# A change to a kernel

A Trainium2 kernel in raw Bass. Each change is traced through the code before it is run; then its result is given, and at the end why.

## The inputs

From the reference program:

~~~python
D_MODEL = 1024
BATCH = 1
SEQ = 512
DEPTH = 2
MEM_LEN = 256
N_MIXERS = 2
N_A = (DEPTH + N_MIXERS - 1) // N_MIXERS
N_B = DEPTH // N_MIXERS
ROPE_THETA = 10000.0
NORM_EPS = 1e-6
DA_HEADS = D_MODEL // 128
DA_QK_DIM = 64
DA_V_DIM = 2 * DA_QK_DIM
DA_Q_BLOCK = 128
DB_PAIRS = ((128, 1), (512, 4), (2048, 16))
DB_SLOTS = 8
DB_HEAD_DIM = 128
DB_Q_BLOCK = 64
XA_HEADS = 4
XA_HEAD_DIM = D_MODEL // XA_HEADS
D_FF = 4 * D_MODEL
kernel_name = 'hybrid_diff_dilated_encoder'
_drawn_inputs = setup_inputs
def setup_inputs(seed: int = 0) -> dict:
    key = jax.random.key(seed)
    ks = jax.random.split(key, 24)
    def gain(k, shape):
        return 1.0 + 0.05 * jax.random.normal(k, shape, jnp.float32)
    def weight(k, shape, fan_in):
        return jax.random.normal(k, shape, jnp.float32) * (fan_in ** -0.5)
    D = D_MODEL
    da_w = DA_HEADS * DA_V_DIM
    db_w = len(DB_PAIRS) * DB_SLOTS * DB_HEAD_DIM
    xa_w = XA_HEADS * XA_HEAD_DIM
    x = jax.random.normal(ks[0], (BATCH, SEQ, D), jnp.float32)
    mem = jax.random.normal(ks[1], (BATCH, MEM_LEN, D), jnp.float32)
    positions = (jnp.arange(SEQ, dtype=jnp.int32)[None, :]
                 + jax.random.randint(ks[2], (BATCH, 1), 0, 1024, dtype=jnp.int32))
    return {
        'x': x,
        'mem': mem,
        'positions': positions,
        'mix_pre_g': gain(ks[3], (DEPTH, D)),
        'mix_post_g': gain(ks[4], (DEPTH, D)),
        'da_w_qkv': weight(ks[5], (N_A, D, 3 * da_w), D),
        'da_lambda': 0.1 * jax.random.normal(ks[6], (N_A, 4, DA_QK_DIM), jnp.float32),
        'da_subln_g': gain(ks[7], (N_A, DA_V_DIM)),
        'da_w_o': weight(ks[8], (N_A, da_w, D), da_w),
        'db_w_qkv': weight(ks[9], (N_B, D, 3 * db_w), D),
        'db_w_o': weight(ks[10], (N_B, DB_SLOTS * DB_HEAD_DIM, D), DB_SLOTS * DB_HEAD_DIM),
        'xa_pre_g': gain(ks[11], (DEPTH, D)),
        'mem_g': gain(ks[12], (DEPTH, D)),
        'xa_wq': weight(ks[13], (DEPTH, D, xa_w), D),
        'xa_wkv': weight(ks[14], (DEPTH, D, 2 * xa_w), D),
        'xa_wo': weight(ks[15], (DEPTH, xa_w, D), xa_w),
        'xa_post_g': gain(ks[16], (DEPTH, D)),
        'ffn_pre_g': gain(ks[17], (DEPTH, D)),
        'w_up': weight(ks[18], (DEPTH, D, D_FF), D),
        'w_down': weight(ks[19], (DEPTH, D_FF, D), D_FF),
        'ffn_post_g': gain(ks[20], (DEPTH, D)),
    }
def setup_inputs(seed=0):
    import zlib
    import numpy as np
    out = dict(_drawn_inputs(seed))
    spreads = {}
    factors = {}
    for name, (base, spread) in spreads.items():
        noise = np.random.default_rng([zlib.crc32(name.encode()), seed]).standard_normal(out[name].shape)
        drawn = base * np.exp(spread * noise) if base else spread * noise
        out[name] = __import__('jax').numpy.asarray(drawn.astype(out[name].dtype))
    for name, factor in factors.items():
        out[name] = (out[name] * factor).astype(out[name].dtype)
    return out
~~~

## The kernel

This version passes the check below. Parts that the changes do not touch are left out, as marked.

~~~python
import math
from contextlib import ExitStack
import numpy as np
import concourse.bass as bass
from concourse import mybir
D = 1024
S = 512
MEM = 256
P = 128
KT = D // P
NB = 512
EPS = 1e-6
# ... lines 13 to 15 left out
GROUPS, DB_DH = 3, 128
HALF = 4
DIL = 4
RADIUS = 64
XA_HEADS, XA_DH = 4, 256
XB = XA_DH // P
FF = 4 * D
CHUNKS = FF // D
# ... lines 24 to 48 left out
UNITS, TOTAL_UNITS = numbered(
    ["qkv0", "o0", "kv0", "xq0", "xo0", "ff0", "qkv1a", "qkv1b", "o1", "kv1", "xq1", "xo1", "ff1"],
    [6, 2, 4, 2, 2, 2 * CHUNKS + 2, 3 * GROUPS, 3 * GROUPS, 2, 4, 2, 2, 2 * CHUNKS + 2])
SPLIT_NAMES = ["pre0", "o0", "mem0", "xpre0", "xo0", "fpre0", "ff0", "pre1", "o1", "mem1", "xpre1", "xo1",
               "fpre1", "ff1"]
SPLITS, _ = numbered(SPLIT_NAMES, [KT * CHUNKS if n.startswith("ff") else KT for n in SPLIT_NAMES])
STAGED_NAMES = [n for n in SPLIT_NAMES if n[:2] in ("me", "ff")]
STAGED, _ = numbered(STAGED_NAMES, [KT * CHUNKS if n.startswith("ff") else KT for n in STAGED_NAMES])
STAT_NAMES = ["pre0", "mem0", "mix0", "xpre0", "xa0", "fpre0", "ff0",
              "pre1", "mix1", "xpre1", "xa1", "fpre1", "ff1"]
STATS, _ = numbered(STAT_NAMES, [1] * len(STAT_NAMES))
# ... lines 60 to 92 left out
    before = sum(POOLED[n] - 1 for n in STAT_NAMES[:STATS[name]] if (n in SUMMED_BY_DVE) == (name in SUMMED_BY_DVE))
# ... lines 94 to 96 left out
def banks_out(u, m, ii=0, nb=4):
    return ii * 4 + (4 * (u // 2) + (m + 1) * (4 // nb))
# ... lines 99 to 106 left out
def build(nc, x, mem, positions, gains, consts, lam, subln_g, da_w_qkv, da_w_o, db_w_qkv, db_w_o,
# ... lines 108 to 114 left out
    with ExitStack() as ctx:
        def sb(name, shape, dt=f32, scope=ctx):
            return scope.enter_context(nc.sbuf_tensor(name, shape, dt))
        def sem(name):
            return ctx.enter_context(nc.semaphore(name))
# ... lines 120 to 130 left out
        stage = sb("stage", [P, 2, S])
# ... lines 132 to 142 left out
        rstd_mem = sb("rstd_mem", [P, MEM])
        rstd_cols = sb("rstd_cols", [P, 2 * DIL])
        small = sb("small", [P, 2, 8])
        with ExitStack() as scope:
            e_sb = sb("e_sb", [P, 3, 1024], scope=scope)
            pT_sb = sb("pT_sb", [P, 2, S], scope=scope)
        with ExitStack() as scope:
            el_sb = sb("el_sb", [P, 3, S], scope=scope)
            near_sb = sb("near_sb", [P, 2, 2 * P], scope=scope)
# ... lines 152 to 158 stand in the diff
            k0 = sb("k0", [P, DA_HEADS, S], scope=scope)
            v0 = sb("v0", [P, S // P, D], scope=scope)
        with ExitStack() as scope:
            q1 = sb("q1", [P, GROUPS, HALF, S], scope=scope)
# ... lines 163 to 175 stand in the diff
            t_hi = sb("t_hi", [P, 4, HALF, S // 2], f32r, scope=scope)
            t_lo = sb("t_lo", [P, 4, HALF, S // 2], f32r, scope=scope)
            angles_sb = sb("angles_sb", [P, 4, S], scope=scope)
        ps = ctx.enter_context(nc.psum_tensor("ps", [P, 8, NB], f32))
# ... lines 180 to 182 left out
        def mixed_temp(b, n):
            row, at = sums_at[b % 2][n]
            return row[:, at:at + QUARTER].rearrange("p (t c) -> p t c", t=HALF)
# ... lines 186 to 207 left out
        bank_done = sem("bank_done")
        bank_out = [sem("bank_out0"), sem("bank_out1")]
# ... lines 210 to 238 left out
        first_read = sem("first_read")
        product_joined = sem("product_joined")
        hidden_relu = sem("hidden_relu")
        folded_base = sem("folded_base")
# ... lines 243 to 248 stand in the diff
        sub_ln = sem("sub_ln")
        sub_rstd = sem("sub_rstd")
        sub_y = sem("sub_y")
        cols_done = sem("cols_done")
# ... lines 253 to 267 left out
        class Attention:
            def __init__(self, name, heads, blocks, dilated=False, narrow=False, first_bank=0):
                self.heads, self.steps, self.blocks = heads, S // P, blocks
                self.first_bank, self.turned_bank = first_bank, 4 - first_bank
                self.narrow = narrow
                self.dilated = dilated
# ... lines 274 to 280 stand in the diff
                self.probs = sem(name + "_probs")
                self.mid = sem(name + "_mid")
# ... lines 283 to 288 stand in the diff
                return ps[:, self.turned_bank + n % 2, b * P:(b + 1) * P]
            def turned_all(self, n):
                return ps[:, self.turned_bank + n % 2, 0:self.blocks * P]
            def score_bank(self, t):
                return self.first_bank + 2 * (t % 2)
            def out_bank(self, h):
                return self.turned_bank + 2 + h % 2
            def narrow_scores(self, t):
                return ps[:, t % 2, 0:MEM]
            def cross_bank(self, k):
                return (6 if k // XB % 2 else 2) + k % XB
# ... lines 300 to 305 stand in the diff
        def wait_loaded(engine, k):
            for n, (first, end) in enumerate(X_LOADS):
                if first <= k < end:
                    engine.wait_ge(x_loaded[n], 16)
        def half_bank(u, m, n):
# ... lines 311 to 319 left out
        def _(sp):
# ... lines 321 to 355 left out
            def after_attention(layer, att):
# ... lines 357 to 359 left out
                if layer == 1:
                    sp.wait_ge(att.weighed, att.n)
# ... lines 362 to 406 left out
        def _(pool):
# ... lines 408 to 424 left out
            def build_masks():
                steps = 0
# ... lines 427 to 548 left out
        def _(act):
# ... lines 550 to 606 left out
            def unit(u, bank=None, ii=0, nb=4, between=None, done=2,
                     second=2, tables_of=None, first_steps=None, after=None, next_block=None):
                for j in range(2):
                    if 2 + j >= done:
                        heads_of(4 * u + 2 + j, ii, mixed=after)
                    if between:
                        between(j)
                for m in range(5):
                    if m == 0 and next_block is not None:
                        for i in range(PRODUCTS - 1):
                            mixed_head(next_block, i, ii, after_unit=u)
                    elif m == 0 and u + 1 < TOTAL_UNITS:
                        heads_of(4 * u + 4, ii)
                    if m == 0 and tables_of is not None:
                        sines(tables_of)
                    if m == second and next_block is None and u + 1 < TOTAL_UNITS:
                        heads_of(4 * u + 5, ii)
                    if m == 4 and next_block is not None:
                        mixed_head(next_block, PRODUCTS - 1, ii, after_unit=u)
                    if first_steps and m < first_steps[2]:
                        attention(first_steps[0], first_steps[1], m)
                    if bank and m < nb:
                        bank(m)
                    if between and m in (1, 3):
                        between(2 + m // 2)
            def copies(u, dst, nb=4, width=NB, scale=None, squares_at=None, between=None, second=2, first_steps=None):
# ... lines 633 to 640 left out
            def root(name, dst=rstd):
                n, width = STATS[name], dst.shape[-1]
                act.wait_ge(stat_done, n + 1)
                nc.scalar.activation(dst[:, :], ps[:, stat_bank(name), 0:width], ACT.Ln,
                                     bias=eps[:, 0:1], scale=1.0 / D).then_inc(ln_done, 1)
                act.wait_ge(ln_done, n + 1)
                nc.scalar.activation(dst[:, :], dst[:, :], ACT.Exp, scale=-0.5).then_inc(rstd_ready, 1)
# ... lines 648 to 658 left out
            def root_front(name):
                b = BOUNDARIES[name]
                act.wait_ge(stat_front, b + 1)
                nc.scalar.activation(rstd[:, FRONT], half_stat(name, 0), ACT.Ln,
                                     bias=eps[:, 0:1], scale=1.0 / D).then_inc(ln_front, 1)
                act.wait_ge(ln_front, b + 1)
                nc.scalar.activation(rstd[:, FRONT], rstd[:, FRONT], ACT.Exp, scale=-0.5).then_inc(rstd_front, 1)
            def root_back(name):
                n = STATS[name]
                act.wait_ge(stat_done, n + 1)
                nc.scalar.activation(rstd[:, BACK], half_stat(name, 1), ACT.Ln,
                                     bias=eps[:, 0:1], scale=1.0 / D).then_inc(ln_done, 1)
# ... lines 671 to 701 left out
            def copy_columns(first_unit, n):
                act.wait_ge(cols_done, n)
                nc.scalar.activation(rstd_cols[:, :], ps[:, 4 * (first_unit % 2), 0:2 * DIL],
                                     ACT.Copy).then_inc(cols_read, 1)
                act.wait_ge(cols_read, n)
            def sines(layer):
                source = angles_sb if layer else y_sb
                act.wait_ge(angles, 2 * layer + 1)
                s = C_SIGN1 if layer else C_SIGN0
                nc.scalar.activation(sin_sb[:, 0, :], source[:, 2, :], ACT.Sin, scale=cst[:, s:s + 1]).then_inc(tables, 1)
                act.wait_ge(angles, 2 * layer + 2)
                nc.scalar.activation(cos_sb[:, 0, :], source[:, 3, :], ACT.Sin).then_inc(tables, 1)
                nc.scalar.preload_act_table_set("natural_log_exp_and_others")
            def attention(a, exp, started, *events):
                for t in range(started, a.n + max(e[0] for e in events) + 1 if events else started + 1):
                    if t < a.n:
                        act.wait_ge(a.taken, t + 1)
                        if t > a.lag:
                            act.wait_ge(a.turned, t - a.lag)
                        exp(a, t)
# ... lines 722 to 731 stand in the diff
                    for after, event in events:
                        h, off = divmod(t - after, a.steps)
                        if off == 0 and 1 <= h <= a.heads:
                            event(a, h - 1)
            def turned_dilated(a, n):
                bank = a.turned_all(n)
                nc.scalar.activation(near_sb[:, n % 2, :], bank[:, 0:2 * P], ACT.Copy).then_inc(a.pT, 1)
                h, t = divmod(n, a.steps)
                for g in range(2):
                    nc.scalar.activation(tile_of(far_sb[:, h % 2, g, :], t), tile_columns(bank[:, (2 + g) * P:(3 + g) * P], t),
                                         ACT.Copy).then_inc(a.pT, 1)
# ... lines 743 to 751 left out
            def exp_cross(a, t):
# ... lines 753 to 764 left out
            def dilated_to_y(a, h):
                act.wait_ge(a.weighed, a.steps * (h + 1))
                nc.scalar.activation(by_token(y_sb[:, h, :]), by_column(ps[:, a.out_bank(h), :]),
                                     ACT.Copy).then_inc(a.o_out, 1)
            def dilated_split(a, h):
                act.wait_ge(a.weighed, a.steps * (h + 1))
                nc.scalar.activation(by_token(act_hi[:, HALF + h, :]), by_column(ps[:, a.out_bank(h), :]),
                                     ACT.Copy).then_inc(hi_ready, 1)
            def first_half_split(k):
                def event(a, h):
                    if h == 0:
                        act.wait_ge(att_l[0].o_out, k + 1)
                        nc.scalar.activation(act_hi[:, k, :], y_sb[:, k, :], ACT.Copy).then_inc(hi_ready, 1)
                return event
            def diff_out(a, h):
                act.wait_ge(a.weighed, a.steps * (h + 1))
                if h >= 2:
                    act.wait_ge(sub_stat, h - 1)
                nc.scalar.activation(stage[:, h % 2, :], ps[:, att_d.out_bank(h), :], ACT.Square).then_inc(sub_sq, 1)
                nc.scalar.activation(y_sb[:, h, :], ps[:, att_d.out_bank(h), :], ACT.Copy).then_inc(a.o_out, 1)
# ... lines 785 to 826 left out
            for n in range(2):
                copies(u + 4 + n, lambda m, n=n: v0[:, m, n * NB:(n + 1) * NB],
                       scale=lambda m: rstd_cols[:, m:m + 1], first_steps=(att_d, exp_diff, 2) if n == 1 else None,
                       between=memory_root if n == 1 else None)
            attention(att_d, exp_diff, 2, (2, diff_out), (5, diff_root), (7, diff_head))
            for layer in range(2):
                if layer == 1:
                    for h in range(2):
# ... lines 835 to 844 left out
                        for g in range(GROUPS):
                            copies(u + g, lambda m, g=g: v1[:, g, m, :],
                                   scale=lambda m, g=g: rstd_cols[:, m + (DIL if g else 0):][:, 0:1],
                                   first_steps=(att_l[h], exp_dilated, 2) if g == GROUPS - 1 else None)
# ... lines 849 to 868 left out
                for n in range(4):
                    def between(j, n=n):
                        if 4 * n + j == FIRST_PLANNED - 1:
                            root(f"mix{layer}")
                        planned(4 * n + j)
                    if n < 2:
                        copies(u + n, lambda m, n=n: xv[:, m, n * NB:(n + 1) * NB], nb=2, between=between)
                    else:
                        copies(u + n, lambda m, n=n: xk[:, 4 * (n - 2) + m, :], width=MEM, between=between)
                u = UNITS[f"xq{layer}"]
                def last_planned(j):
                    if j < 2:
# ... lines 881 to 888 stand in the diff
                v = u + 1
                def square_front(k):
                    act.wait_ge(front_done, 4 * BOUNDARIES[f"xa{layer}"] + (k - 4 | 1) + 1)
                    nc.scalar.activation(sq[:, k, FRONT], half_bank(v, k - 4, 0),
                                         ACT.Square).then_inc(sq_front, 1)
                def square_back(k):
                    act.wait_ge(bank_done, 4 * v + (k - 4 | 1) + 1)
# ... lines 896 to 901 left out
                def squares_of(up, c):
                    def bank(m):
                        n = 4 * up + m
                        act.wait_ge(bank_out[(u + up) % 2], banks_out(u + up, m, c * 2))
                        act.wait_ge(hi_ready, c * KT + (split + n - 1))
                        act.wait_ge(lo_ready, c * KT + (split + n - 1))
                        nc.scalar.activation(stage[:, n % 2, :], half[:, n % 2, :], ACT.Square).then_inc(staged, 1)
                        act.wait_ge(staged, c * KT + (first + n + 1))
                        nc.scalar.activation(ff_hi[:, n, :], stage[:, n % 2, :], ACT.Copy).then_inc(hi_ready, 1)
# ... lines 911 to 915 left out
                def folded_inputs(j):
                    if j == 1:
                        act.wait_ge(bank_done, 4 * (u + 1) + 4)
                        act.wait_ge(folded_base, KT * (layer + 1))
                        for rows, cols in INPUT_QUARTERS:
                            nc.scalar.activation(act_hi[:, rows, cols], sq[:, rows, cols], ACT.Copy).then_inc(folded_hi, 1)
                def folded_sums(j):
                    if j == 1:
                        for n, (rows, cols) in enumerate(SUM_QUARTERS):
                            act.wait_ge(folded_sum, 4 * layer + n + 1)
                            nc.scalar.activation(t_hi[:, n], sq[:, rows, cols], ACT.Copy).then_inc(folded_hi, 1)
# ... lines 927 to 946 left out
                for j in range(2):
                    heads_of(4 * v + 2 + j)
                    for k in (2 * j, 2 * j + 1):
                        act.wait_ge(bank_out[(v - 1) % 2], banks_out(v - 1, k))
# ... lines 951 to 960 left out
        def _(dve):
            steps = 0
# ... lines 963 to 1014 left out
            def unit(u, bank=None, ii=0, between=None, done=2, ahead=2, second=2, first_steps=None, next_block=None):
                for j in range(2):
                    if 2 + j >= done:
                        rests_of(4 * u + 2 + j, ii)
                    if between:
                        between(j)
                for m in range(5):
                    if m == 0 and next_block is not None:
                        for i in range(PRODUCTS - 1):
                            mixed_rest(next_block, i, ii)
                    elif m == 0 and u + 1 < TOTAL_UNITS:
                        rests_of(4 * u + 4, ii)
                    if m == 0 and first_steps:
                        first_steps()
                    if m == second and next_block is None and u + 1 < TOTAL_UNITS:
                        rests_of(4 * u + 5, ii)
                    if (m == 3 and ahead == 3) or (m == 2 and ahead == 4):
                        rests_of(4 * u + 6, ii)
                    if m == 3 and ahead == 4:
                        rests_of(4 * u + 7, ii)
                    if bank and m < 4:
                        bank(m)
                    if between and m in (1, 3):
                        between(2 + m // 2)
            def rope_banks(u, dst, n0, swap, ii=0, scaling=None, staged_cosines=False, in_halves=False, **kw):
                def pieces(ap):
                    return ap.rearrange("p o (a b) -> p (o a) b", a=2) if in_halves else ap
                def bank(m):
# ... lines 1043 to 1051 left out
                    for at in range(0, P, swap):
                        to = at ^ swap
# ... lines 1054 to 1185 left out
            def unscale_tables(factor):
                nonlocal scalings
                last_query = UNITS["qkv0"] + 1
                dve.wait_ge(bank_out[last_query % 2], banks_out(last_query, 3))
# ... lines 1190 to 1208 left out
                nc.vector.tensor_scalar(cosine, turns, -1.0, math.pi / 2, ALU.mult, ALU.add).then_inc(angles, 1)
            def attention(a, take, probs, steps, *events):
                def mid(ins):
                    a.mids += 1
# ... lines 1213 to 1218 stand in the diff
                    if 1 <= t <= a.n:
                        probs(a, t - 1, mid)
                    for after, event in events:
                        h, off = divmod(t - after, a.steps)
                        if off == 0 and 1 <= h <= a.heads:
                            event(h - 1)
            def take_max(a, t, mid):
                if a.narrow:
                    scores, count = a.narrow_scores(t), 1
# ... lines 1228 to 1260 left out
            def angles_between(layer):
                def between(j):
# ... lines 1263 to 1285 left out
            for n in range(4):
                dst = q0 if n < 2 else k0
                rope_banks(u + n, lambda m, dst=dst, n=n: dst[:, 4 * (n % 2) + m:4 * (n % 2) + m + 1, :],
                           4 * n, DA_DQ // 2, scaling=scalings_at.get(n), done=(2, 4, 3, 3)[n], ahead=3 if n else 4,
                           second=2 if n else 0, between=angles_between(0) if n == 0 else None)
# ... lines 1291 to 1313 left out
            for layer in range(2):
# ... lines 1315 to 1355 left out
                u = UNITS[f"kv{layer}"]
                def planned(at):
# ... lines 1358 to 1360 left out
                    renew(3 * layer, layer, "mix_post_g", i, f"xpre{layer}", layer, "xa_pre_g", k)
                for n in range(4):
                    unit(u + n, between=lambda j, n=n: planned(4 * n + j))
                def last_planned(j):
                    if j < 2:
# ... lines 1366 to 1381 stand in the diff
                    for k in range(XB * h, XB * (h + 1)):
                        rest(f"xo{layer}", k, act_lo[:, k, :], act_hi[:, k, :], ps[:, a.cross_bank(k), :])
                attention(a, take_max, probs_plain, range(2, a.n + 5), (4, head_rests))
                unit(UNITS[f"xo{layer}"])
                v = UNITS[f"xo{layer}"] + 1
# ... lines 1387 to 1389 left out
                u, first, split = UNITS[f"ff{layer}"], STAGED[f"ff{layer}"], SPLITS[f"ff{layer}"]
                def relus_of(up, c):
                    def bank(m):
                        n = 4 * up + m
                        in_halves = up == 0 and isinstance(c, int) and c == 0
                        dve.wait_ge(bank_done, c * 16 + (4 * (u + up) + (m | 1 if in_halves else m) + 1))
                        dve.wait_ge(staged, c * KT + (first + n - 1))
                        hidden, source, scale = half[:, n % 2, :], ps[:, 4 * ((u + up) % 2) + m, :], rstd[:, :]
                        if in_halves:
                            hidden, scale = [ap.rearrange("p (a b) -> p a b", a=2) for ap in (hidden, scale)]
                            source = both_halves(u, m)
                        nc.vector.scalar_tensor_tensor(hidden, source, 0.0, scale, ALU.max, ALU.mult
                                                       ).then_inc(bank_out[(u + up) % 2], 1)
# ... lines 1403 to 1405 left out
                def square_rest(n, c):
                    dve.wait_ge(hi_ready, c * KT + (split + n + 1))
                    nc.vector.tensor_tensor(ff_lo[:, n, :], stage[:, n % 2, :], ff_hi[:, n, :].bitcast(f32),
                                            ALU.subtract).then_inc(lo_ready, 1)
                def share_of(u, down, c=0):
                    v = u + down
                    def bank(m):
                        tile = y_sb[:, 4 * down + m, :]
                        dve.wait_ge(bank_done, c * 8 + (4 * v + m + 1))
                        dve.wait_ge(bank_out[v % 2], banks_out(v - 2, m, c))
                        nc.vector.tensor_tensor(tile, ps[:, 4 * (v % 2) + m, :], tile,
                                                ALU.add).then_inc(bank_out[v % 2], 1)
# ... lines 1418 to 1427 left out
                def inputs_and_sums(j):
                    if j == 1:
                        for n, (rows, cols) in enumerate(INPUT_QUARTERS):
                            dve.wait_ge(folded_hi, FOLDED * layer + n + 1)
                            nc.vector.tensor_tensor(act_lo[:, rows, cols], sq[:, rows, cols], act_hi[:, rows, cols].bitcast(f32),
                                                    ALU.subtract).then_inc(folded_lo, 1)
                        a11, a12, a22, a21 = [sq[:, rows, cols] for rows, cols in SUM_QUARTERS]
                        dve.wait_ge(folded_lo, FOLDED * layer + 3)
                        for n, (dst, left, right) in enumerate(((a11, a12, a11), (a12, a22, a12), (a22, a22, a11), (a21, a21, a22))):
                            dve.wait_ge(folded_sum, 4 * layer + n)
                            nc.vector.tensor_tensor(dst, left, right, ALU.subtract).then_inc(folded_sum, 1)
# ... lines 1439 to 1483 left out
        def _(pe):
            def unit(u, hi, lo, split, ii=0, split_ii=0, tokens=None, nb=4, width=NB, last_bank=None, before_pair={},
                     early=False, after=None):
                s = 4 * (u % 2)
                if u >= 2:
                    pe.wait_ge(bank_out[u % 2], ii * 4 + 4 * (u // 2))
                if after is not None:
                    block_out(after, ii)
                for j in range(4):
                    if j in before_pair:
                        before_pair[j]()
                    if early and j == 0:
                        pe.wait_ge(w_hi_ready, 4 * u + 1)
                        pe.wait_ge(hi_ready, split + 1)
                        for weights in (w_hi, w_lo):
                            if weights is w_lo:
                                pe.wait_ge(w_lo_ready, 4 * u + 1)
                            for m in range(nb):
                                c = slice(m * P, (m + 1) * P)
                                nc.tensor.matmul(ps[:, s + m, :], weights[:, 0, 0, c], hi[:, 0],
                                                 start=(weights is w_hi), stop=False)
                    else:
                        pe.wait_ge(w_lo_ready, ii * 8 + (4 * u + j + 1))
                    for a in range(2):
                        k = 2 * j + a
                        pe.wait_ge(lo_ready, split_ii * KT + (split + k + 1))
                        for m in range(nb):
                            if last_bank and k == 0 and m == 3 and not early:
                                last_bank()
                            wh, wl = w_hi[:, j, a], w_lo[:, j, a]
                            if tokens is None:
                                c = slice(m * P, (m + 1) * P)
                                passes = ((wl[:, c], hi[:, k]), (wh[:, c], lo[:, k]), (wh[:, c], hi[:, k]))
                            else:
                                th, tl = tokens(hi[:, k], m), tokens(lo[:, k], m)
                                passes = ((tl, wh), (th, wl), (th, wh))
                            if early and k == 0:
                                passes = passes[1:2]
                            for n, (left, right) in enumerate(passes):
                                last = nc.tensor.matmul(ps[:, s + m, 0:width], left, right,
                                                        start=(k == 0 and n == 0 and not early),
                                                        stop=(k == KT - 1 and n == 2))
                            if k == KT - 1:
                                last.then_inc(bank_done, 4 // nb)
                    if j < 3:
                        last.then_inc(pair_used, 1)
# ... lines 1530 to 1532 left out
            def mixed_unit(layer, n, ii=0, after_units=None):
# ... lines 1534 to 1537 left out
                for s in range(2):
# ... lines 1539 to 1544 left out
                    for i in range(PRODUCTS):
# ... lines 1546 to 1552 left out
                        hi, lo = inputs[i]
# ... lines 1554 to 1559 left out
            def unit_in_halves(u, hi, lo, split, front=None, before_pair={}, last_bank=None, boundary=None):
                pe.wait_ge(bank_out[u % 2], 4 * (u // 2))
                for n, cols in enumerate(HALVES):
                    for j in range(4):
# ... lines 1564 to 1567 left out
                        for a in range(2):
# ... lines 1569 to 1574 left out
                            for m in range(4):
# ... lines 1576 to 1586 left out
                                if k == KT - 1 and n == 1:
                                    last.then_inc(bank_done, 1)
# ... lines 1589 to 1592 left out
            def statistic(name, squares=sq):
                v, width, late = STAT_BEFORE[name], squares.shape[-1], list(range(POOLED[name], KT))
                if v >= 2:
                    pe.wait_ge(bank_out[v % 2], 4 * (v // 2))
# ... lines 1597 to 1605 left out
            def statistic_front(name):
                v, b = STAT_BEFORE[name], BOUNDARIES[name]
                pe.wait_ge(bank_out[v % 2], 4 * (v // 2))
# ... lines 1609 to 1632 left out
            def columns(v):
                pe.wait_ge(bank_out[v % 2], banks_out(v - 2, 0))
# ... lines 1635 to 1640 left out
            def attention(steps, a, scores, scores_read, per_step, weigh, o_free, banks_free, head_stat=None):
                for t in steps:
                    if t < a.n:
                        if t >= 2:
                            pe.wait_ge(scores_read, per_step * (t - 1))
                        scores(t // a.steps, t % a.steps, t).then_inc(a.scores, 1)
                    if a.lag <= t < a.n + a.lag:
                        n = t - a.lag
                        if n == 0:
# ... lines 1650 to 1666 stand in the diff
            def o_read(read):
                def o_free(h):
                    if h >= 2:
                        pe.wait_ge(read, h - 1)
                return o_free
            def p_of(a, n, b):
                return a.p[:, n % 2, b * P:(b + 1) * P]
# ... lines 1674 to 1712 left out
            def values_out():
                last_v = UNITS["qkv0"] + 5
                pe.wait_ge(bank_out[last_v % 2], banks_out(last_v, 3))
            diff = (att_d, scores_diff, att_d.exps, 2, weigh_diff, o_read(sub_ln), values_out, head_stat)
            def diff_starts():
                pe.wait_ge(ln_done, STATS["mem0"] + 1)
                pe.wait_ge(rope_done, 16)
                pe.wait_ge(bank_out[(u + 4) % 2], banks_out(u + 4, 3))
# ... lines 1721 to 1727 left out
            for layer in range(2):
                if layer == 1:
                    split = SPLITS["pre1"]
                    for h in range(2):
# ... lines 1732 to 1750 left out
                        def scores_dilated(h, tile, t):
                            b = a.score_bank(t)
                            keys = k1[:, 0, h, tile * P:(tile + 2) * P] if tile < DIL - 1 else \
# ... lines 1754 to 1762 left out
                        def weigh_dilated(h, tile, n):
                            out_bank = ps[:, a.out_bank(h), :]
                            for b in range(2):
                                keys = tile + b if tile < DIL - 1 else (DIL - 1) * b
# ... lines 1767 to 1777 left out
                        def o_split(head):
                            if head >= 2:
                                pe.wait_ge(lo_ready, SPLITS["o1"] + HALF + head - 1)
                        def values_out():
                            pe.wait_ge(bank_out[last_v % 2], banks_out(last_v, 3))
                        dilated = (a, scores_dilated, a.taken, 1, weigh_dilated,
                                   o_read(a.o_out) if h == 0 else o_split, values_out)
                        def dilated_starts():
                            pe.wait_ge(rope_done, 16 + 8 * GROUPS * (h + 1))
                            pe.wait_ge(bank_out[(last_v - 1) % 2], banks_out(last_v - 1, 3))
# ... lines 1788 to 1797 left out
                u = UNITS[f"kv{layer}"]
                split = SPLITS[f"mem{layer}"]
                for n in range(2):
                    unit(u + n, mem_hi, mem_lo, split, tokens=natural, nb=2,
                         before_pair={2: lambda: statistic(f"mix{layer}")} if n == 0 else {})
                for n in range(2, 4):
                    unit(u + n, mem_hi, mem_lo, split, width=MEM, last_bank=sums_read(f"mix{layer}"))
# ... lines 1805 to 1822 stand in the diff
                        pe.wait_ge(lo_ready, SPLITS[f"xo{layer}"] + XB * (h - 1))
                def queries_out():
                    pe.wait_ge(bank_out[(u + 1) % 2], banks_out(u + 1, 3))
# ... lines 1826 to 1834 stand in the diff
                attention(range(2, a.n + 1), *cross)
                xo = UNITS[f"xo{layer}"]
                pe.wait_ge(a.exps, a.n)
                pe.wait_ge(lo_ready, SPLITS[f"xo{layer}"] + XB * (XA_HEADS - 1))
                unit(xo, act_hi, act_lo, SPLITS[f"xo{layer}"],
                     before_pair={1: lambda: attention(range(a.n + 1, a.n + 6), *cross)})
                last_unit(f"xa{layer}", xo + 1, act_hi, act_lo, SPLITS[f"xo{layer}"])
                u = UNITS[f"ff{layer}"]
# ... lines 1843 to 1896 left out
~~~

## The check

Each version is built for the chip and then run in the instruction-level simulator with its race detector on. The run must end, and the outputs must be finite and agree with the reference within bounds. A version can fail by a data race, a semaphore race, a deadlock, NaN or inf, wrong values, a read of memory that it has not written, or a refusal by the build. The simulator fills memory that was never written with NaN and refuses most reads of bytes that still belong to an earlier tile.

## Change 1, to the kernel above

~~~diff
--- before.py
+++ after.py
@@ -152,7 +152,8 @@
             far_sb = sb("far_sb", [P, 2, 2, S], scope=scope)
         with ExitStack() as scope:
             ex_sb = sb("ex_sb", [P, 4, MEM], scope=scope)
-            pxT_sb = sb("pxT_sb", [P, 2, MEM], scope=scope)
+            pxT_hi = sb("pxT_hi", [P, 2, MEM // P, 2 * P], f32r, scope=scope)
+            pxT_lo = sb("pxT_lo", [P, 2, MEM // P, 2 * P], f32r, scope=scope)
         sq = sb("sq", [P, KT, S])
         with ExitStack() as scope:
             q0 = sb("q0", [P, DA_HEADS, S], scope=scope)
@@ -163,13 +164,20 @@
             k1 = sb("k1", [P, GROUPS, HALF, S], scope=scope)
             v1 = sb("v1", [P, GROUPS, S // P, HALF * P], scope=scope)
         with ExitStack() as scope:
-            xq = sb("xq", [P, KT, S], scope=scope)
+            xq_hi = sb("xq_hi", [P, KT, S], f32r, scope=scope)
             xk = sb("xk", [P, KT, MEM], scope=scope)
             xv = sb("xv", [P, MEM // P, D], scope=scope)
             mem_hi = sb("mem_hi", [P, KT, MEM], f32r, scope=scope)
             mem_lo = sb("mem_lo", [P, KT, MEM], f32r, scope=scope)
             mem_sb = sb("mem_sb", [P, KT, MEM], scope=scope)
             mem_sq = sb("mem_sq", [P, KT, MEM], scope=scope)
+        with ExitStack() as scope:
+            below = sb("below", [P, KT, S], f32r, scope=scope)
+            xk_lo = sb("xk_lo", [P, KT, MEM], f32r, scope=scope)
+            xv_lo = sb("xv_lo", [P, MEM // P, D], f32r, scope=scope)
+            xk_hi = sb("xk_hi", [P, KT, MEM], f32r, scope=scope)
+            xv_hi = sb("xv_hi", [P, MEM // P, D], f32r, scope=scope)
+            xq_lo = sb("xq_lo", [P, KT, S], f32r, scope=scope)
         with ExitStack() as scope:
             ff_hi = sb("ff_hi", [P, KT, S], f32r, scope=scope)
             ff_lo = sb("ff_lo", [P, KT, S], f32r, scope=scope)
@@ -243,6 +251,10 @@
         folded_hi = sem("folded_hi")
         folded_sum = sem("folded_sum")
         folded_lo = sem("folded_lo")
+        query_hi = sem("query_hi")
+        query_lo = sem("query_lo")
+        memory_hi = sem("memory_hi")
+        memory_lo = sem("memory_lo")
         rope_done = sem("rope_done")
         sub_sq = sem("sub_sq")
         sub_stat = sem("sub_stat")
@@ -274,7 +286,7 @@
                 self.copies = 3 if dilated else 1
                 self.lag = 3 if narrow else 2
                 self.n = heads * self.steps
-                self.e, self.p = (el_sb, near_sb) if dilated else (ex_sb, pxT_sb) if narrow else (e_sb, pT_sb)
+                self.e, self.p = (el_sb, near_sb) if dilated else (ex_sb, pxT_hi) if narrow else (e_sb, pT_sb)
                 self.scores = sem(name + "_scores")
                 self.taken = sem(name + "_taken")
                 self.exps = sem(name + "_exps")
@@ -283,6 +295,7 @@
                 self.mids = 0
                 self.turned = sem(name + "_turned")
                 self.pT = sem(name + "_pT")
+                self.pT_lo = sem(name + "_pT_lo") if narrow else None
                 self.weighed = sem(name + "_weighed")
                 self.o_out = sem(name + "_o_out")
             def turn_banks(self, n, b):
@@ -300,6 +313,12 @@
         att_d = Attention("diff", DA_HEADS, S // P)
         att_l = [Attention(f"dil{h}", HALF, S // P, dilated=True, first_bank=4 * (1 - h)) for h in range(2)]
         att_x = [Attention(f"cross{i}", XA_HEADS, MEM // P, narrow=True) for i in range(2)]
+        def pair_place(p, n):
+            return p[:, n // 2 % 2, :, (n % 2) * P:(n % 2 + 1) * P]
+        def memory_halves(n):
+            if n < 2:
+                return [keys[:, n * HALF:(n + 1) * HALF, :] for keys in (xk, xk_hi, xk_lo)]
+            return [values[:, n - 2, :] for values in (xv, xv_hi, xv_lo)]
         def gcol(layer, name, k):
             n = layer * len(LAYER_GAINS) + LAYER_GAINS.index(name)
             return gain[:, n, k:k + 1]
@@ -722,10 +741,15 @@
                     if a.lag <= t < a.n + a.lag:
                         n = t - a.lag
                         act.wait_ge(a.turned, n + 1)
-                        if n >= 2:
+                        if a.narrow and n >= 4:
+                            act.wait_ge(a.weighed, 2 * (n // 2) - 2)
+                        elif n >= 2 and not a.narrow:
                             act.wait_ge(a.weighed, n - 1)
                         if a.dilated:
                             turned_dilated(a, n)
+                        elif a.narrow:
+                            nc.scalar.activation(pair_place(pxT_hi, n), a.turned_all(n).rearrange("p (b c) -> p b c", b=a.blocks),
+                                                 ACT.Copy).then_inc(a.pT, 1)
                         else:
                             nc.scalar.activation(a.p[:, n % 2, 0:a.blocks * P], a.turned_all(n),
                                                  ACT.Copy).then_inc(a.pT, 1)
@@ -881,8 +905,22 @@
                         planned(16 + j)
                     if j == 1:
                         planned(18)
-                unit(u, lambda m: root(f"xpre{layer}") if m == 0 else None, between=last_planned)
-                unit(u + 1, first_steps=(att_x[layer], exp_cross, 2), second=4)
+                        for n in range(4):
+                            v = UNITS[f"kv{layer}"] + n
+                            act.wait_ge(bank_out[v % 2], banks_out(v, 3))
+                        act.wait_ge(bank_done, 4 * u)
+                        for n in range(4):
+                            source, to, _ = memory_halves(n)
+                            nc.scalar.activation(to, source, ACT.Copy).then_inc(memory_hi, 1)
+                def query_head(k):
+                    act.wait_ge(bank_out[(u + k // 4) % 2], banks_out(u + k // 4, k % 4))
+                    nc.scalar.activation(xq_hi[:, k, :], stage[:, k % 2, :], ACT.Copy).then_inc(query_hi, 1)
+                def first_queries(m):
+                    if m == 0:
+                        root(f"xpre{layer}")
+                    query_head(m)
+                unit(u, first_queries, between=last_planned)
+                unit(u + 1, lambda m: query_head(4 + m), first_steps=(att_x[layer], exp_cross, 2), second=4)
                 attention(att_x[layer], exp_cross, 2, (3, head_split))
                 u = UNITS[f"xo{layer}"]
                 copies(u, lambda m: y_sb[:, m, :], squares_at=0)
@@ -1213,6 +1251,13 @@
                     ins.then_inc(a.mid, 1)
                     dve.wait_ge(a.mid, a.mids)
                 for t in steps:
+                    if a.narrow and 0 <= t - a.lag - 1 < a.n:
+                        n = t - a.lag - 1
+                        dve.wait_ge(a.pT, n + 1)
+                        if n >= 4:
+                            dve.wait_ge(a.weighed, 2 * (n // 2) - 2)
+                        nc.vector.tensor_tensor(pair_place(pxT_lo, n), a.turned_all(n).rearrange("p (b c) -> p b c", b=a.blocks),
+                                                pair_place(pxT_hi, n).bitcast(f32), ALU.subtract).then_inc(a.pT_lo, 1)
                     if t < a.n:
                         dve.wait_ge(a.scores, t + 1)
                         take(a, t, mid)
@@ -1366,16 +1411,32 @@
                         planned(16 + j)
                     if j == 1:
                         planned(18)
+                        for n in range(4):
+                            source, hi, lo = memory_halves(n)
+                            dve.wait_ge(memory_hi, 4 * layer + n + 1)
+                            nc.vector.tensor_tensor(lo, source, hi.bitcast(f32),
+                                                    ALU.subtract).then_inc(memory_lo, 1)
+                def query_rest(k):
+                    dve.wait_ge(query_hi, KT * layer + k + 1)
+                    nc.vector.tensor_tensor(xq_lo[:, k, :], stage[:, k % 2, :], xq_hi[:, k, :].bitcast(f32),
+                                            ALU.subtract).then_inc(query_lo, 1)
                 u = UNITS[f"xq{layer}"]
                 a = att_x[layer]
                 for n in range(2):
                     def queries(m, n=n):
                         if n == 0 and m == 0:
                             dve.wait_ge(rstd_ready, STATS[f"xpre{layer}"] + 1)
+                        k = 4 * n + m
                         dve.wait_ge(bank_done, 4 * (u + n) + m + 1)
-                        nc.vector.scalar_tensor_tensor(xq[:, 4 * n + m, :], ps[:, 4 * ((u + n) % 2) + m, :],
+                        if k >= 2:
+                            dve.wait_ge(query_lo, KT * layer + k - 1)
+                        nc.vector.scalar_tensor_tensor(stage[:, k % 2, :], ps[:, 4 * ((u + n) % 2) + m, :],
                                                        XA_DH ** -0.5, rstd[:, :], ALU.mult, ALU.mult
                                                        ).then_inc(bank_out[(u + n) % 2], 1)
+                        if m >= 1:
+                            query_rest(k - 1)
+                        if m == 3:
+                            query_rest(k)
                     unit(u + n, queries, between=last_planned if n == 0 else None, second=4 if n else 2, first_steps=None if n == 0 else
                          lambda: attention(a, take_max, probs_plain, range(2)))
                 def head_rests(h):
@@ -1650,17 +1711,19 @@
                             banks_free()
                         pe.wait_ge(a.probs, n + 1)
                         if n > 1:
-                            pe.wait_ge(a.pT, a.copies * (n - 1))
+                            pe.wait_ge(a.pT_lo if a.narrow else a.pT, a.copies * (n - 1))
                         for b in range(a.blocks):
                             last = nc.tensor.transpose(a.turn_banks(n, b),
                                                        a.e[:, n % (a.lag + 1), b * P:(b + 1) * P], ident[:, :])
                         last.then_inc(a.turned, 1)
                     if a.lag < t <= a.n + a.lag:
                         n = t - a.lag - 1
-                        pe.wait_ge(a.pT, a.copies * (n + 1))
-                        if n % a.steps == 0:
+                        if a.narrow and n % 2 == 0:
+                            continue
+                        pe.wait_ge(a.pT_lo if a.narrow else a.pT, a.copies * (n + 1))
+                        if n % a.steps < 1 + a.narrow:
                             o_free(n // a.steps)
-                        weigh(n // a.steps, n % a.steps, n).then_inc(a.weighed, 1)
+                        weigh(n // a.steps, n % a.steps, n).then_inc(a.weighed, 1 + a.narrow)
                     h, off = divmod(t - 4, a.steps)
                     if head_stat and off == 0 and 1 <= h <= a.heads:
                         head_stat(h - 1)
@@ -1805,18 +1868,22 @@
                 u = UNITS[f"xq{layer}"]
                 unit(u, act_hi, act_lo, SPLITS[f"xpre{layer}"], before_pair={3: lambda: statistic(f"xpre{layer}")})
                 def scores_cross(h, s, t):
-                    v, m = divmod(XB * h + XB - 1, 4)
-                    pe.wait_ge(bank_out[(u + v) % 2], banks_out(u + v, m))
+                    pe.wait_ge(query_lo, KT * layer + XB * (h + 1))
                     for b in range(XB):
-                        last = nc.tensor.matmul(a.narrow_scores(t), xq[:, XB * h + b, s * P:(s + 1) * P],
-                                                xk[:, XB * h + b, :], start=(b == 0), stop=(b == XB - 1))
+                        k, c = XB * h + b, slice(s * P, (s + 1) * P)
+                        for p, (left, right) in enumerate(((xq_lo[:, k, c], xk_hi[:, k, :]), (xq_hi[:, k, c], xk_lo[:, k, :]),
+                                                           (xq_hi[:, k, c], xk_hi[:, k, :]))):
+                            last = nc.tensor.matmul(a.narrow_scores(t), left, right, start=(b == 0 and p == 0),
+                                                    stop=(b == XB - 1 and p == 2))
                     return last
                 def weigh_cross(h, s, n):
                     for d in range(XB):
+                        c = slice((XB * h + d) * P, (XB * h + d + 1) * P)
                         for b in range(MEM // P):
-                            c = (XB * h + d) * P
-                            last = nc.tensor.matmul(ps[:, a.cross_bank(XB * h + d), s * P:(s + 1) * P], xv[:, b, c:c + P], p_of(a, n, b),
-                                                    start=(b == 0), stop=(b == MEM // P - 1))
+                            hi, lo = [p[:, n // 2 % 2, b, :] for p in (pxT_hi, pxT_lo)]
+                            for p, (left, right) in enumerate(((xv_lo[:, b, c], hi), (xv_hi[:, b, c], lo), (xv_hi[:, b, c], hi))):
+                                last = nc.tensor.matmul(ps[:, a.cross_bank(XB * h + d), (s - 1) * P:(s + 1) * P], left, right,
+                                                        start=(b == 0 and p == 0), stop=(b == MEM // P - 1 and p == 2))
                     return last
                 def split_read(h):
                     if h >= 2:
@@ -1826,9 +1893,7 @@
                 a = att_x[layer]
                 cross = (a, scores_cross, a.exps, 1, weigh_cross, split_read, queries_out)
                 def cross_starts():
-                    for n in range(4):
-                        v = UNITS[f"kv{layer}"] + n
-                        pe.wait_ge(bank_out[v % 2], banks_out(v, 3))
+                    pe.wait_ge(memory_lo, 4 * (layer + 1))
                     attention(range(2), *cross)
                 unit(u + 1, act_hi, act_lo, SPLITS[f"xpre{layer}"], last_bank=sums_read(f"xpre{layer}"),
                      before_pair={3: cross_starts})
~~~

### Trace

**Step 1. Hunks in order.**
- SBUF: `pxT_sb` (2 KiB per partition) becomes `pxT_hi` and `pxT_lo` (4 KiB each). `xq` becomes `xq_hi`. A new scope holds `below`, `xk_lo`, `xv_lo`, `xk_hi`, `xv_hi`, `xq_lo`.
- Semaphores: `query_hi`, `query_lo`, `memory_hi`, `memory_lo`, and `pT_lo` per narrow attention.
- Helpers: `pair_place`, `memory_halves`.
- ACT: narrow turned copies go to pair slots; memory heads run in `last_planned(1)`; `query_head(k)` runs per bank.
- DVE: `pxT_lo` rests, memory rests, queries through `stage`, query rests.
- PE: turns and weighs wait on `pT_lo`; weighing runs once per pair, +2. Scores and weighs use three f32r passes, and `cross_starts` waits on `memory_lo`.

**Step 2. Layout of the first overlays.** `e_sb` 12 KiB + `pT_sb` 4 KiB = 16 KiB, the size of `sq`, which begins where those closed scopes began. Now `ex_sb` 4 + 4 + 4 = 12 KiB, inside `sq`. `pxT_hi` lies on `sq` rows 2-3, `pxT_lo` on rows 4-5. Could `sq` still be live? The last xpre squares feed `statistic`; ACT's `root` waits `stat_done` before any cross step. Later, xo squares need `bank_done` of xo. PE issues those last matmuls after the weighs in pair 1, and the Trainium skill's TensorE page says matmuls complete in program order. Both ends are covered.

**Step 3. Layout of the second overlays.** Old scope: `xq_hi` 0-16 KiB, `xk` 16-24, `xv` 24-32, `mem_hi` 32-40, `mem_lo` 40-48, `mem_sb` 48-56, `mem_sq` 56-64. New scope: `below` 0-16, `xk_lo` 16-24, `xv_lo` 24-32, `xk_hi` 32-40, `xv_hi` 40-48, `xq_lo` 48-64. The q1 scope already takes 72 KiB, so the peak does not grow.

**Step 4. Memory split.** Does `xk_hi` overwrite `mem_hi` while PE reads it? ACT has `act.wait_ge(bank_done, 4 * u)`, u=12: all units 0-11 finished, kv0 (8-11) included; the nb=2 units add 2 per bank, 4 in all. `xk_lo` is `xk` itself: DVE subtracts in place, element on element, after `memory_hi` ≥ 4*layer+n+1, when ACT has read that quarter. The operation has two SBUF inputs, which has no 2-port mode, so the overlap is exact and ascending. ACT's earlier `xk` writes are waited through `banks_out(v, 3)`. PE's removed kv waits are implied by `memory_lo` ≥ 4(layer+1).

**Step 5. `xq_lo` over `mem_sb` and `mem_sq`.** In layer 0 their readers fed the memory split and statistic, both before the kv units completed; DVE writes `xq_lo` after `bank_done` of unit 12. In layer 1 v1 (48-72 KiB) also covers `mem_sb`, so it has to be filled again. The load lines are left out; the printed SP wait is `att.weighed`, long after cross0. ff scopes: `ff_hi`, `ff_lo`, `t_hi`, `t_lo` are written after ff banks, hence after PE's cross reads.

**Step 6. Queries through `stage`.** Unit u: k=0 writes slot 0; k=1 writes slot 1, then rest 0 (lo=1); k=2 needs lo ≥ 1, then rest 1 (2); k=3 needs 2, then rests 2 and 3 (4). Unit u+1: k=4 needs 3, k=5 needs 4 and then rest 4 (5), k=6 needs 5, k=7 needs 6, ending at 8. Each rest waited `query_hi`, so ACT's read of the slot is finished too, and the DVE read-after-write on `stage` is covered by the same chain. Earlier `stage` readers precede the kv matmuls. ff's later `stage` writes follow PE's completion of cross, which waited `query_lo`.

**Step 7. Can the first steps hang?** ACT unit u: `root` precedes `query_head(0)`, and DVE's k=0 needs `rstd_ready`, so the order agrees. Unit u+1, ACT m=0: exp t=0, then `query_head(4)`. DVE runs takes 0 and 1 and probs 0 before k=4. PE's scores 0 and 1 need `query_lo` ≥ 2 and `memory_lo`, both from unit u. Probs 0 needs exp 0, already issued ahead of `query_head(4)`. DVE then reaches k=4. No circle.

**Step 8. Banks for scores.** u is 12 and 50, both even: unit u holds banks 0-3. Scores use banks 0, 1, and `query_lo` ≥ 2 means k=0,1 were read. Weigh banks 2, 3 and 6, 7 come after `queries_out`, taken at turn 0. Turned banks are 4, 5.

**Step 9. Pair ring.** n=0,1 go to slot 0, n=2,3 to slot 1, n=4 to slot 0. ACT at n=4 waits weighed ≥ 2, at 5: 2, at 6: 4, at 15: 12. PE adds 2 after odd n, so after n=1 the value is 2 and after n=15 it is 16. DVE uses the same bound for `pxT_lo`, right for both. DVE reads a turned bank after `a.pT` ≥ n+1, so not beside ACT; PE's turn n waits `pT_lo` ≥ n-1, so bank n%2 was read by both.

**Step 10. Steady order and tail.** PE t=5: scores 5; turn 2 waits `pT_lo` 1 (DVE t=4); weigh 1 waits `pT_lo` 2 (DVE t=5's first act, needing ACT t=4, turn 1 at PE t=4). DVE t=4's take needs scores 4, issued before any wait on DVE t=5. Head 0: ACT t=7 waits weighed 4, given by PE's weigh 3 at t=7, which needs DVE t=7 and ACT t=6. Head 2: `o_free(2)` now falls at n=9, t=13, its first write; DVE t=8 supplied it.
Before xo, PE waits `lo_ready` for heads 0-2: weigh 11 at t=15, ACT t=15, DVE t=16, whose `pT_lo(12)` needs turn 12 at PE t=15. Then t=17: turn 14 needs `pT_lo` 13 (DVE t=16). Weigh 13 follows, t=18 turns 15, t=19 weighs 15. DVE's range ends at t=20, past n=15 at t=19. ACT ends at 19 with head 3. Outside the weigh block the `continue` skips only `head_stat`, None here.

**Step 11. Arithmetic and legality.** Output columns for s=1 are 0:256, for s=3 256:512; each group opens once and closes before the next opens, so clearing bank bits spares finished data. The source view [P,2,128] matches `pair_place`. Keys contract over 128 partitions; the high·high, low·high and high·low passes rebuild the product. All matmul operands are f32r SBUF tiles and outputs are fp32 within one bank. The DVE subtraction has one PSUM input and one SBUF input.

**Step 12. Weighing.** No fault found. The riskiest access is `xk_lo`/`xv_lo` written over their own source, closed by `dve.wait_ge(memory_hi, 4 * layer + n + 1)`; next is `xk_hi` over `mem_hi`, closed by the `bank_done` wait. What remains is left-out users of `sq` or `stage`. The forecast is a pass.

Verdict before the run: it passes the check (chance of passing: 83 in 100).

### Result

The version passed the check. It also gave the right result on a Trainium2 chip.

## Why change 1 passed

A near version deadlocked:

~~~text
DeadlockException: Deadlock detected!
simulate(): machine quiescent with 18 timeline(s) still parked — deadlock:
  core 0 I-10595: parked on SemWait { wait: SyncWait { sync_type: semaphore, id: 109, ant_name: Some("bank_out1"), wait_mode: sem_ge_imm, wait_value: Some(28), wait_reg: None }, receive_overhead_ns: 12 }
  core 0 I-1330: parked on SemWait { wait: SyncWait { sync_type: semaphore, id: 113, ant_name: Some("sq_ready"), wait_mode: sem_ge_imm, wait_value: Some(34), wait_reg: None }, receive_overhead_ns: 8 }
[cut]
~~~

From that version to this one:

~~~diff
--- before.py
+++ after.py
@@ -252,5 +252,4 @@
         folded_sum = sem("folded_sum")
         folded_lo = sem("folded_lo")
-        query_staged = sem("query_staged")
         query_hi = sem("query_hi")
         query_lo = sem("query_lo")
@@ -318,7 +317,7 @@
             return p[:, n // 2 % 2, :, (n % 2) * P:(n % 2 + 1) * P]
         def memory_halves(n):
-            keys, values = [(slice(0, HALF), slice(HALF, KT))[n % 2] for n in range(2)], range(MEM // P)
-            return [[t[:, r] for t, r in zip((ks, ks, vs, vs), (*keys, *values))][n]
-                    for ks, vs in ((xk, xv), (xk_hi, xv_hi), (xk_lo, xv_lo))]
+            if n < 2:
+                return [keys[:, n * HALF:(n + 1) * HALF, :] for keys in (xk, xk_hi, xk_lo)]
+            return [values[:, n - 2, :] for values in (xv, xv_hi, xv_lo)]
         def gcol(layer, name, k):
             n = layer * len(LAYER_GAINS) + LAYER_GAINS.index(name)
@@ -915,5 +914,5 @@
                             nc.scalar.activation(to, source, ACT.Copy).then_inc(memory_hi, 1)
                 def query_head(k):
-                    act.wait_ge(query_staged, KT * layer + k + 1)
+                    act.wait_ge(bank_out[(u + k // 4) % 2], banks_out(u + k // 4, k % 4))
                     nc.scalar.activation(xq_hi[:, k, :], stage[:, k % 2, :], ACT.Copy).then_inc(query_hi, 1)
                 def first_queries(m):
@@ -1419,5 +1418,4 @@
                                                     ALU.subtract).then_inc(memory_lo, 1)
                 def query_rest(k):
-                    dve.wait_ge(query_staged, KT * layer + k + 1)
                     dve.wait_ge(query_hi, KT * layer + k + 1)
                     nc.vector.tensor_tensor(xq_lo[:, k, :], stage[:, k % 2, :], xq_hi[:, k, :].bitcast(f32),
@@ -1435,5 +1433,5 @@
                         nc.vector.scalar_tensor_tensor(stage[:, k % 2, :], ps[:, 4 * ((u + n) % 2) + m, :],
                                                        XA_DH ** -0.5, rstd[:, :], ALU.mult, ALU.mult
-                                                       ).then_inc(query_staged, 1)
+                                                       ).then_inc(bank_out[(u + n) % 2], 1)
                         if m >= 1:
                             query_rest(k - 1)
~~~

The easiest place to break it is where the queries change destination. The DVE op that writes `stage[:, k % 2, :]` also drains a PSUM bank, and `.then_inc(bank_out[(u + n) % 2], 1)` keeps that release. `bank_out` is cumulative: `banks_out(13, 3)` is 4·6 + 4 = 28. In `queries_out`, PE waits for `bank_out1` to reach 28 before its first cross turn. After the kv units it stands at 24, and the four query banks of unit 13 supply the rest.

The near version raised `query_staged` there instead, so `bank_out1` stays at 24. Its message shows a wait on `bank_out1` for 28. The parked instruction is likely PE's `queries_out` of layer 0, since PE meets it before the second xo unit (15), which needs the same 28. The message names neither engine nor line. The `sq_ready` wait for 34 is likely downstream; its lines are not printed.

In the passing version `query_head` waits on that same `bank_out` count, and `query_rest` waits on `query_hi`. The staged value is therefore still ordered without another semaphore. The deciding rule comes from the code: each unit must add four to its parity's `bank_out`. The message confirms that a wait for 28 is never met.

The trace in hindsight. The forecast was right. Steps 6, 7, 9 and 10 decided it: `query_lo` ends at 8 per layer, the pair ring waits `weighed` 2, 2, 4 and 12, and the tail ends at DVE t=20. Step 8 relied on `queries_out` but never counted `bank_out1` from 24 to 28, the place where the near version stopped. Step 5 (the refill of `mem_sb`, left open), step 10 (the wait of ACT's head event) and the closing doubt about other users of `sq` and `stage` rested on left-out lines. The pass settles them for the simulator, and the chip run gave the right result.

To carry over. When a change redirects an instruction that drains a PSUM bank and gives it a new handshake, recount the cumulative release semaphore for that unit against every later wait on it, even those in unchanged lines.
